# A change to a kernel

A Trainium2 kernel in Tile. Each change is traced through the code before it is run; then its result is given, and at the end why.

## The inputs

From the reference program:

~~~python
D_MODEL = 1024
BATCH = 1
SEQ = 2048
DEPTH = 2
GRID_W = 64
CTX_LEN = 256
HEAD_DIM = 64
MIX_WIDTH = D_MODEL
GROUP_WIDTH = MIX_WIDTH // 2
N_Q_HEADS = GROUP_WIDTH // HEAD_DIM
N_KV_HEADS = N_Q_HEADS // 4
KV_WIDTH = N_KV_HEADS * HEAD_DIM
HYENA_WIDTH = GROUP_WIDTH
HYENA_ORDER = 2
HYENA_SHORT_CONV = 3
HYENA_EMB = 33
HYENA_HIDDEN = 64
HYENA_DECAY_TARGET = 1e-2
HYENA_SHORT_DECAY_PCT = 0.3
HYENA_LONG_DECAY_PCT = 1.5
Q_BLOCK = 128
WINDOW = 128
NA_ROWS = 8
NA_COLS = 16
ROPE_THETA = 10000.0
EPS = 1e-6
NEG_INF = -1e30
N_EVEN = (DEPTH + 1) // 2
N_ODD = DEPTH // 2
EVEN_SPLITS = (GROUP_WIDTH, KV_WIDTH, KV_WIDTH, (HYENA_ORDER + 1) * HYENA_WIDTH, GROUP_WIDTH, HYENA_WIDTH)
ODD_SPLITS = (GROUP_WIDTH, KV_WIDTH, KV_WIDTH, GROUP_WIDTH, GROUP_WIDTH, GROUP_WIDTH, GROUP_WIDTH, GROUP_WIDTH)
IN_WIDTH = sum(EVEN_SPLITS)
kernel_name = "hybrid_flow_backbone"
_drawn_inputs = setup_inputs
def setup_inputs(seed: int = 0) -> dict:
    key = jax.random.key(seed)
    keys = iter(jax.random.split(key, 32))
    def nrm(shape, std):
        return std * jax.random.normal(next(keys), shape, jnp.float32)
    n_filter_out = HYENA_ORDER * 2 * HYENA_WIDTH
    n_hy_in = (HYENA_ORDER + 1) * HYENA_WIDTH
    return {
        'x': nrm((BATCH, SEQ, D_MODEL), 1.0),
        'c': nrm((BATCH, D_MODEL), 1.0),
        'ctx': nrm((BATCH, CTX_LEN, D_MODEL), 1.0),
        'c_ctx': nrm((D_MODEL,), 1.0),
        'norm_g': 1.0 + nrm((DEPTH, D_MODEL), 0.1),
        'w_ada': nrm((DEPTH, D_MODEL, 3 * D_MODEL), D_MODEL ** -0.5),
        'b_ada': nrm((DEPTH, 3 * D_MODEL), 0.01),
        'w_in': nrm((DEPTH, D_MODEL, IN_WIDTH), D_MODEL ** -0.5),
        'w_out': nrm((DEPTH, MIX_WIDTH, D_MODEL), MIX_WIDTH ** -0.5),
        'glob_q_norm': 1.0 + nrm((N_EVEN, HEAD_DIM), 0.1),
        'glob_k_norm': 1.0 + nrm((N_EVEN, HEAD_DIM), 0.1),
        'hy_conv_w': nrm((N_EVEN, HYENA_SHORT_CONV, n_hy_in), HYENA_SHORT_CONV ** -0.5),
        'hy_conv_b': nrm((N_EVEN, n_hy_in), 0.01),
        'hy_w1': nrm((N_EVEN, HYENA_EMB, HYENA_HIDDEN), HYENA_EMB ** -0.5),
        'hy_b1': nrm((N_EVEN, HYENA_HIDDEN), 0.01),
        'hy_w2': nrm((N_EVEN, HYENA_HIDDEN, HYENA_HIDDEN), HYENA_HIDDEN ** -0.5),
        'hy_b2': nrm((N_EVEN, HYENA_HIDDEN), 0.01),
        'hy_freq': 1.0 + nrm((N_EVEN, HYENA_HIDDEN), 0.1),
        'hy_w3': nrm((N_EVEN, HYENA_HIDDEN, n_filter_out), HYENA_HIDDEN ** -0.5),
        'hy_skip': nrm((N_EVEN, HYENA_ORDER, HYENA_WIDTH), 0.5),
        'win_q_norm': 1.0 + nrm((N_ODD, HEAD_DIM), 0.1),
        'win_k_norm': 1.0 + nrm((N_ODD, HEAD_DIM), 0.1),
        'win_sink': nrm((N_ODD, N_Q_HEADS), 0.5),
        'nat_q_norm': 1.0 + nrm((N_ODD, HEAD_DIM), 0.1),
        'nat_k_norm': 1.0 + nrm((N_ODD, HEAD_DIM), 0.1),
        'nat_rpb': nrm((N_ODD, N_Q_HEADS, 2 * NA_ROWS - 1, 2 * NA_COLS - 1), 0.1),
    }
def setup_inputs(seed=0):
    import zlib
    import numpy as np
    out = dict(_drawn_inputs(seed))
    spreads = {}
    factors = {'ctx': 8.0,
     'glob_q_norm': 8.0,
     'glob_k_norm': 8.0,
     'win_q_norm': 8.0,
     'win_k_norm': 21.414,
     'win_sink': 8.0,
     'nat_q_norm': 8.0,
     'nat_k_norm': 8.0,
     'nat_rpb': 200.0}
    for name, (base, spread) in spreads.items():
        noise = np.random.default_rng([zlib.crc32(name.encode()), seed]).standard_normal(out[name].shape)
        drawn = base * np.exp(spread * noise) if base else spread * noise
        out[name] = jnp.asarray(drawn.astype(out[name].dtype))
    for name, factor in factors.items():
        out[name] = (out[name] * factor).astype(out[name].dtype)
    return out
~~~

## The kernel

This version passes the check below. Parts that the changes do not touch are left out, as marked.

~~~python
import math
from contextlib import ExitStack
import numpy as np
import concourse.bass as bass
from concourse import mybir
from concourse.masks import make_identity
F32 = mybir.dt.float32
BF16 = mybir.dt.bfloat16
F32R = mybir.dt.float32r
AF = mybir.ActivationFunctionType
ALU = mybir.AluOpType
AX = mybir.AxisListType
PSUM = bass.MemoryType.PSUM
DRAM = bass.MemoryType.DRAM
P = 128
# ... lines 16 to 25 left out
def flow_kernel(tc, I, C, out):
    nc = tc.nc
    with ExitStack() as ctx:
        kern(ctx, tc, nc, I, C, out)
def kern(ctx, tc, nc, I, C, out):
    cp = ctx.enter_context(tc.tile_pool(name="cp", bufs=1))
    dr = ctx.enter_context(tc.tile_pool(name="dr", bufs=1, space=DRAM))
    V, S, G, T = nc.vector, nc.scalar, nc.gpsimd, nc.tensor
# ... lines 34 to 47 left out
    S.activation(th, cc, AF.Tanh, scale=0.5)
    V.scalar_tensor_tensor(out=th, in0=th, scalar=1.0, in1=cc, op0=ALU.add, op1=ALU.mult)
    for j in range(2):
        V.tensor_scalar(out=sil[:, :, j], in0=th[:, j, :], scalar1=0.5, scalar2=None, op0=ALU.mult)
# ... lines 52 to 72 left out
    def ada_mods(layer, sb, tag, nb, ps, tags, ngc, pa):
# ... lines 74 to 82 left out
        for cd in range(2):
            V.scalar_tensor_tensor(out=gs[:, 1, cd, :], in0=gs[:, 1, cd, :], scalar=1.0, in1=ngc, op0=ALU.add, op1=ALU.mult)
        mods[layer] = gs
    def ada_gates(layer, pa):
        modM[layer] = M = cp.tile([64, 512], F32, tag=f"modM{layer}", name=f"modM{layer}")
        S.copy(M, pa[0:64, :])
    def rsqrt(sb, y, v, w, tag, bufs=2):
        S.activation(y, v, AF.Sqrt)
        V.reciprocal(y, y)
        t = sb.tile([P, w], F32, tag=tag, name="rsq", bufs=bufs)[:y.shape[0], :y.shape[1]]
        V.tensor_tensor(out=t, in0=v, in1=y, op=ALU.mult)
        V.tensor_tensor(out=t, in0=t, in1=y, op=ALU.mult)
        V.tensor_scalar(out=t, in0=t, scalar1=-0.5, scalar2=1.5, op0=ALU.mult, op1=ALU.add)
        V.tensor_tensor(out=y, in0=y, in1=t, op=ALU.mult)
    def cmul(sb, Y, pX, pH, real0, nb=2):
        cmul_h(Y, cmul_x(sb, pX, nb), pH, real0)
    def cmul_x(sb, pX, nb):
        lo, hi = slice(0, 64), slice(64, P)
        X = sb.tile([P, 512], F32, tag="cmX", name="cmX", bufs=nb)
        A = sb.tile([P, 512], F32, tag="cmt", name="cmt", bufs=nb)
        S.copy(A, pX)
        S.copy(X[lo], pX[hi])
        S.copy(X[hi], pX[lo])
        return A, X
    def cmul_h(Y, AX_, pH, real0):
        lo, hi = slice(0, 64), slice(64, P)
        A, X = AX_
        V.tensor_tensor(out=A, in0=pH, in1=A, op=ALU.mult)
        V.tensor_tensor(out=X, in0=pH, in1=X, op=ALU.mult)
        V.tensor_tensor(out=Y[lo], in0=A[lo], in1=A[hi], op=ALU.subtract)
        V.tensor_tensor(out=Y[hi], in0=X[lo], in1=X[hi], op=ALU.add)
# ... lines 114 to 125 left out
    XA = dr.tile([2, 64, 64, 512], F32, tag="XA", name="XA")
    XC = dr.tile([2, 32, 2, 64, 512], F32, tag="XC", name="XC")
# ... lines 128 to 135 left out
    def qk_evac(sb, pst, ps, nh, tt, dst, rt, npt, r0):
# ... lines 137 to 140 left out
        V.tensor_reduce(out=ss[:, :nh], in_=sq[:, :n].rearrange("p (h d) -> p h d", d=64), axis=AX.X, op=ALU.add)
        V.tensor_scalar(out=ss[:, :nh], in0=ss[:, :nh], scalar1=1.0 / 64, scalar2=EPS, op0=ALU.mult, op1=ALU.add)
# ... lines 143 to 147 left out
        V.tensor_tensor(out=x3, in0=p3, in1=rs[:, :nh].unsqueeze(2).to_broadcast([P, nh, 64]), op=ALU.mult)
# ... lines 149 to 151 left out
        if rp is not None and tt < 16:
            G.tensor_tensor(out=x3, in0=x3, in1=gr.unsqueeze(1).to_broadcast([P, nh, 64]), op=ALU.mult)
            t2 = sb.tile([P, 512], F32, tag="t2", name=f"t2{tt}", bufs=1)
            xs = xn[:, :n].rearrange("p (h a b) -> p h a b", b=2, a=32)[:, :, :, ::-1]
            G.tensor_tensor(out=t2[:, :n].rearrange("p (h a b) -> p h a b", b=2, a=32), in0=xs,
                            in1=rp[:, 1, tt - r0, :].rearrange("p (a b) -> p a b", b=2).unsqueeze(1).to_broadcast([P, nh, 32, 2]), op=ALU.mult)
            V.tensor_tensor(out=q3, in0=x3, in1=rp[:, 0, tt - r0, :].unsqueeze(1).to_broadcast([P, nh, 64]), op=ALU.mult)
            G.tensor_tensor(out=qn[:, :n], in0=qn[:, :n], in1=t2[:, :n], op=ALU.add)
# ... lines 160 to 167 left out
        for b in range(2):
            pb = pt[64 * b:64 * b + 64, :np_, :]
            S.copy(tv[0:64, b, :np_, :], pb)
            V.tensor_tensor(out=tv[64:P, b, :np_, :], in0=pb, in1=tv[0:64, b, :np_, :].bitcast(F32), op=ALU.subtract)
        nc.sync.dma_start(dst.rearrange("h p t -> p h t"), tq[:, :nh, :].bitcast(F32))
    def mm3(*jobs):
        for kt in range(8):
            for ps, a, b in jobs:
# ... lines 176 to 181 left out
    def load_w(src, n):
        his, los = [], []
        slots = [r for r in rings for _ in range(r[2])]
        raw = rings[0][0] if raws[0] is None else raws[0]
        m = 512 // n
        for kt in range(0, 8, m):
# ... lines 188 to 193 left out
            S.copy(hi, w)
            G.tensor_tensor(out=lo, in0=w, in1=hi.bitcast(F32), op=ALU.subtract)
# ... lines 196 to 199 left out
    class Proj:
        def load_rope(self):
# ... lines 202 to 204 left out
            nc.sync.dma_start(self.rp[:, :, :n, :], C['rope'][:, :, t0:t0 + n, :])
        def __init__(self, layer, rg, hp, sb, lp, ps, npt, mms):
            self.layer, self.rg, self.hp, self.sb, self.lp, self.ps, self.npt = layer, rg, hp, sb, lp, ps, npt
            self.mms = [m for m in mms for _ in range(m[2])]
# ... lines 209 to 226 left out
        def stats(self, blk, xs):
# ... lines 228 to 232 left out
            V.tensor_scalar(out=ssq[:, :nt], in0=ssq[:, :nt], scalar1=1.0 / 1024, scalar2=EPS, op0=ALU.mult, op1=ALU.add)
# ... lines 234 to 237 left out
        def norm(self, blk, xs):
            gs, (cd, t0, n, j) = mods[self.layer], blk
            hi, lo = self.hT[j]
            for kt in range(8):
# ... lines 242 to 248 left out
                V.tensor_tensor(out=lo[:, kt, :], in0=h, in1=hi[:, kt, :].bitcast(F32), op=ALU.subtract)
        def blocks(self, cx):
            return [b for b in self.g if cx or not b[0]]
        def rows(self, f0, nf, cx, ev):
            wl = load_w(I['w_in'][self.layer][:, f0:f0 + nf], nf)
            todo = [(j, i * P, (16 if cd else t0 // P) + i) for cd, t0, n, j in self.blocks(cx) for i in range(n // P)]
            for k in range(0, len(todo), 1):
# ... lines 256 to 258 left out
                for ps, j, off, tt in out:
                    ev(ps, tt)
        def cols(self, f0, gate, dst, cx):
            sb = self.rg
            wl = load_w(I['w_in'][self.layer][:, f0:f0 + 512], 512)
            for cd, t0, n, j in self.blocks(cx):
                gt = 2048 if cd else t0
                for ft in range(4):
# ... lines 267 to 271 left out
                    if gate:
                        S.activation(o[:, :n], ps[:, :n], AF.Tanh, scale=0.5)
                        V.scalar_tensor_tensor(out=o[:, :n], in0=o[:, :n], scalar=1.0, in1=ps[:, :n], op0=ALU.add, op1=ALU.mult)
# ... lines 275 to 280 left out
        def ev_v(self, dst):
            def f(ps, tt):
                vt = self.rg.tile([P, 512], F32, tag="bo", name="vt", bufs=3)
                S.copy(vt, ps)
                nc.sync.dma_start(dst[tt], vt)
            return f
        def ev_kv(self, gain, dk, dv):
            gr = self.gain(gain)
            def f(ps, tt):
                qk_evac(self.sb, self.ps, ps[:, 0:128], 2, tt, dk[:, :, tt * P:(tt + 1) * P], (self.rp, gr), self.npt, self.r0)
                vt = self.sb.tile([P, P], F32, tag="vt", name="vt", bufs=2)
                S.copy(vt, ps[:, 128:256])
                nc.sync.dma_start(dv[tt], vt)
            return f
    def finish_y(sb, y, ft, t0, n, yT=yT, tags=("yhi", "ylo"), bufs=2, eng=None):
        hi = sb.tile([P, 512], F32R, tag=tags[0], name="yhi", bufs=bufs)
        lo = sb.tile([P, 512], F32R, tag=tags[1], name="ylo", bufs=bufs)
        S.copy(hi[:, :n], y)
        (eng or V).tensor_tensor(out=lo[:, :n], in0=y, in1=hi[:, :n].bitcast(F32), op=ALU.subtract)
# ... lines 300 to 302 left out
    def stack(dst, src):
        for i in range(2):
            S.copy(dst[i][half[i]], src[half[i]])
            V.tensor_tensor(out=dst[i][half[1 - i]], in0=src[half[i]], in1=dst[i][half[i]].bitcast(F32), op=ALU.subtract)
    SC = 7
    def scr(sb, nm):
        return sb.tile([P, 512], F32, tag="s", name=nm, bufs=SC)
    def sine(sb, dst, ps, b, fr, n):
        a = scr(sb, "sna")[:, :n]
        k = scr(sb, "snk")[:, :n]
        V.tensor_scalar(out=a, in0=ps, scalar1=b, scalar2=fr, op0=ALU.add, op1=ALU.mult)
        V.tensor_scalar(out=k, in0=a, scalar1=1.0 / PI2, scalar2=MAGIC, op0=ALU.mult, op1=ALU.add)
        V.tensor_scalar(out=k, in0=k, scalar1=MAGIC, scalar2=None, op0=ALU.subtract)
        for c in (PIA, PIB):
            V.scalar_tensor_tensor(out=a, in0=k, scalar=-c, in1=a, op0=ALU.mult, op1=ALU.add)
        V.tensor_scalar(out=a, in0=a, scalar1=3.1415925, scalar2=-3.1415925, op0=ALU.min, op1=ALU.max)
# ... lines 319 to 321 left out
    def filter_loads(sb, ztiles):
        zf, ld = {}, []
        D = dict(zf=zf)
        def add(nm, t, *pairs):
# ... lines 326 to 334 left out
        feats(256, C['zfc'], 0)
        t = new("w1", 33, 64)
        add("w1", t, (t, I['hy_w1'][0]))
        t = new("pc", P, 3)
        add("pc", t, *[(t[:, i:i + 1], twice(I[nm][0], 1, [[1, 1]])) for i, nm in enumerate(('hy_b1', 'hy_b2', 'hy_freq'))])
        t = new("w2", P, 64)
        add("w2", t, (t, twice(I['hy_w2'][0], 64, [[1, 64]])))
        for c in range(0, 2048, 512):
            feats(2048, C['zf'], c)
        t = new("dl", P, 512)
        add("dl", t, (t, bcast_rows(C['delta'][0], P)))
        t = new("dscc", P, 4)
        add("dscc", t, (t, C['dscc']))
# ... lines 348 to 354 left out
        add("dsc", t, (t, C['dsc']))
        D["dA"] = t = scr(sb, "dA")[:, 0:P]
        ld.append(lambda t=t: nc.sync.dma_start(t, C['dftAf']))
        return D, ld
    rc = [cp.tile([P, 2, 4], F32, tag=f"rc{i}", name=f"rc{i}") for i in range(2)]
    def filters(sb, ps, D):
# ... lines 361 to 363 left out
        def split(hi, lo, src):
            S.copy(hi, src)
            V.tensor_tensor(out=lo, in0=src, in1=hi.bitcast(F32), op=ALU.subtract)
# ... lines 367 to 371 left out
        hd, hc = new("hd", P, 2048, dt=F32), [new("st", P, 512, bufs=2 * 1)[:, 0:256] for _ in range(2)]
        diag = [[new(f"bd{i}{j}", P, 4, 2, 2, 32) for j in range(2)] for i in range(2)]
        for t in diag[0] + diag[1]:
            G.memset(t.bitcast(F32), 0.0)
# ... lines 376 to 392 left out
        def taps(nq, mm, dcol, behind, ctxt):
            acc = {}
            first = []
            wait = []
            for q in list(range(1, nq)) + [0]:
                dec = scr(sb, "dec")
                S.activation(dec, dl, AF.Exp, scale=dcol[:, q:q + 1])
                for o in range(2):
# ... lines 401 to 407 left out
                    if o not in acc:
                        acc[o] = sb.tile([P, 512], F32, tag=f"acc{o}", name=f"acc{o}")
                        V.tensor_copy(acc[o], sq)
                    else:
                        G.tensor_tensor(out=acc[o], in0=acc[o], in1=sq, op=ALU.add)
                    if not q:
                        first.append(tp)
# ... lines 415 to 420 left out
            for o in range(2):
                pt = ps.tile([P, 512], F32, tag="x", name="pss", bufs=3)
                for k in range(4):
                    T.matmul(pt[:, k:k + 1], acc[o][:, k * P:(k + 1) * P], ones[:, 0:1], start=True, stop=True)
                v = sb.tile([P, 4], F32, tag="ssv", name="ssv", bufs=2)
                V.tensor_scalar(out=v, in0=pt[:, 0:4], scalar1=EPS, scalar2=None, op0=ALU.add)
# ... lines 427 to 434 left out
                V.tensor_tensor(out=first[o][0:1, :], in0=first[o][0:1, :], in1=v, op=ALU.add)
                behind(o, 0, first[o])()
# ... lines 437 to 452 left out
        def emit_l(o, q, tp):
            st = [new("st", P, 512, bufs=2 * 1) for _ in range(2)]
            split(*st, tp)
            return lambda: stage_a(o, q, st)
        def stage_a(o, q, st):
            pA = ps.tile([P, 512], F32, tag="x", name="pA", bufs=3)
            for i, (x, y) in enumerate(three):
                T.matmul(pA, (dAh, dAl)[x], st[y], start=(i == 0), stop=(i == 2))
            ev = scr(sb, "fev")
            cnt[0] += 1
            if cnt[0] % 2:
                V.tensor_copy(ev, pA)
            else:
                S.copy(ev, pA)
            nc.sync.dma_start(fA[o, 2 * q:2 * q + 2].rearrange("j c d -> (j c) d"), ev)
# ... lines 468 to 479 left out
        V.tensor_scalar(out=w[:, 8:12, :], in0=w[:, 8:12, :], scalar1=0.5, scalar2=None, op0=ALU.mult)
        return w
    def sconv(u, k, n, t0, w, nat, prm):
# ... lines 483 to 486 left out
        V.scalar_tensor_tensor(out=prm, in0=nat(u[:, 0:n]), scalar=w[:, k, 0:1], in1=prm, op0=ALU.mult, op1=ALU.add)
        V.scalar_tensor_tensor(out=prm, in0=nat(u[:, 2:n + 2]), scalar=w[:, k, 2:3], in1=prm, op0=ALU.mult, op1=ALU.add)
    def quarters(dst, even, odd):
        V.tensor_tensor(out=dst[:, 0], in0=even[:, 0], in1=even[:, 1], op=ALU.add)
        V.tensor_tensor(out=dst[:, 1], in0=even[:, 0], in1=even[:, 1], op=ALU.subtract)
        return [[dst[:, 0]], [dst[:, 1]], [odd[:, 0], odd[:, 1]], [odd[:, 0], odd[:, 1]]]
    def ctx_hyena(sb, ps):
        w = conv_weights(1)
        zc = sb.tile([P, 3, 2, 512], F32, tag="zc", name="zc")
        for part in range(3):
# ... lines 497 to 502 left out
            for t in range(2):
# ... lines 504 to 506 left out
                S.copy(zc[:, part, t, :], pt.rearrange("p a b -> p (a b)"))
        src = zc[:, 0]
        for o in range(2):
# ... lines 510 to 513 left out
            V.tensor_tensor(out=even, in0=tpc[:, 0:2], in1=tpc[:, 2:4], op=ALU.add)
            odd = tpc[:, 0:2]
            V.tensor_tensor(out=odd, in0=odd, in1=tpc[:, 2:4], op=ALU.subtract)
            hs, xs = quarters(tpc[:, 2:4], even, odd), quarters(sb.tile([P, 2, 512], F32, tag="te", name="xe", bufs=1), src, src)
            for m in range(4):
                dF = sb.tile([P, 2, P], F32, tag="dF", name="dF", bufs=2)
                nc.sync.dma_start(dF, C['dftF'][:, :, m * P:(m + 1) * P])
# ... lines 521 to 527 left out
            zn = zc[:, 0]
            for t in range(2):
                dI = sb.tile([P, 4, P], F32, tag="dI", name="dI", bufs=2)
                nc.sync.dma_start(dI, C['dftI'][:, :, t * P:(t + 1) * P])
# ... lines 532 to 534 left out
                V.tensor_tensor(out=zn[:, t, :], in0=pY, in1=zc[:, o + 1, t, :], op=ALU.mult)
            src = zn
# ... lines 537 to 545 left out
    def first_stage(sb):
        dA = sb.tile([P, P], F32, tag="dA", name="dA")
        nc.sync.dma_start(dA, C['dftA'])
        hi = sb.tile([P, P], F32R, tag="dAh", name="dAh")
        lo = sb.tile([P, P], F32R, tag="dAl", name="dAl")
        S.copy(hi, dA)
        V.tensor_tensor(out=lo, in0=dA, in1=hi.bitcast(F32), op=ALU.subtract)
# ... lines 553 to 561 left out
    def latent_conv(sb, ps, pool2, ztile, etile):
        w = convw[0] = conv_weights(0)
        dA = first_stage(sb)[0]
        for part, ch in [(p, h) for p in range(2) for h in range(2)]:
            ucs = []
            for ct in (2 * ch, 2 * ch + 1):
                k = part * 4 + ct
                uc = sb.tile([P, 64, 32], F32, tag="uc", name="uc", bufs=4)
                for hf in range(2):
# ... lines 571 to 580 left out
                    for j in (0, 2):
                        V.scalar_tensor_tensor(out=prm, in0=v[j], scalar=w[:, k, j:j + 1], in1=prm, op0=ALU.mult, op1=ALU.add)
                ucs.append(uc.rearrange("p s n -> p (s n)"))
            cs = slice(256 * ch, 256 * ch + 256)
            for g in range(0, 16, 2):
# ... lines 586 to 592 left out
                if part == 1:
                    if g % 4 == 0:
                        zt = etile().rearrange("p (g c) -> p g c", c=256)
                    S.copy(zt[:, g % 4:g % 4 + 2, :], pt)
                    if g % 4:
                        nc.sync.dma_start(zD[g - 2:g + 2, :, cs].rearrange("g p c -> p g c"), zt)
                    continue
                zt = [ztile(g // 2 % 2).rearrange("p (g c) -> p g c", c=256) for _ in range(2)]
                stack(zt, pt)
                ev = etile().rearrange("p (h g c) -> p h g c", h=2, c=256)
                for h in range(2):
                    pA = ps.tile([P, 2, 256], F32, tag="x", name="hpA", bufs=3)
                    dA(pA, zt, h)
                    (S.copy if h else V.tensor_copy)(ev[:, h], pA)
                    nc.sync.dma_start(XA[0].rearrange("(g h j) r d -> h (j r) g d", h=2, j=2)[h, :, g:g + 2, cs], ev[:, h])
    def hyena_steps(sb, ps):
        dA = first_stage(sb)[1]
        dD = sb.tile([P, 64], F32, tag="hdD", name="hdD")
        nc.sync.dma_start(dD, C['dftD'])
        yb = sb.tile([P, 4, 2048], F32, tag="yb", name="yb")
# ... lines 613 to 632 stand in the diff
            if b == 3:
                G.memset(u[:, 513:514], 0.0)
            nc.sync.dma_start(u[:, lo - t0 + 1:hi - t0 + 1], u0[k, :, lo:hi])
            gt = sb.tile([P, 512], F32, tag="hz", name="hgt", bufs=2)
            nc.sync.dma_start(gt, g0[4 + ct, :, t0:t0 + 512])
            y = yb[:, ct, t0:t0 + 512]
            S.activation(y, u[:, 1:513], AF.Identity, bias=w[:, k, 3:4], scale=w[:, k, 1:2])
            for j in (0, 2):
                if j == 0:
                    V.scalar_tensor_tensor(out=y, in0=u[:, j:j + 512], scalar=w[:, k, j:j + 1], in1=y, op0=ALU.mult, op1=ALU.add)
                else:
                    t = sb.tile([P, 512], F32, tag="hzn", name="hx2", bufs=2)
                    S.activation(t, u[:, j:j + 512], AF.Copy, scale=w[:, k, j:j + 1])
                    G.tensor_tensor(out=y, in0=y, in1=t, op=ALU.add)
            G.tensor_tensor(out=y, in0=y, in1=gt, op=ALU.mult)
        def load_k(o, k2):
# ... lines 649 to 659 stand in the diff
            pC = bank("hpC")
# ... lines 661 to 667 stand in the diff
            D["X", o, k2] = cmul_x(sb, pX, 1)
        def forward_h(o, k2):
            pH = bank("hpH")
            T.matmul(pH, D["dB", o, k2 // 4][:, k2 % 4, :], D.pop(("in", o, k2))[1], start=True, stop=True)
            D["Y", o, k2] = Y = sb.tile([P, 512], F32, tag="hY", name="hY", bufs=3)
            cmul_h(Y, D.pop(("X", o, k2)), pH, k2 == 0)
            if o == 0 and k2 % 2:
                last_gate(*divmod(k2 // 2, 4))
        def load_g(o, g):
            if o == 0:
                xt = sb.tile([P, 512], F32, tag="hz", name="hx", bufs=2)
                nc.sync.dma_start(xt, zD[g])
                D["xt", g] = xt
# ... lines 681 to 687 stand in the diff
        def last(o, g):
            D["pD", o, g] = pD = bank("hpD")
            for h, di in enumerate(D.pop(("di", o, g))):
                T.matmul(pD[64 * h:64 * h + 64, :], dD, di, start=True, stop=True)
# ... lines 692 to 697 stand in the diff
        def after(o, g):
            zn = D.pop(("zn", o, g))
            if o == 0:
                stage_a(1, g, zn)
            else:
                pt = ps.tile([P, 4, P], F32, tag="h", name="hpt", bufs=HB)
                for ct in range(4):
                    T.transpose(pt[:, ct, :], zn[:, ct * P:(ct + 1) * P], ident)
                yv = yb.rearrange("p c (n g j) -> p g c j n", g=16, j=4)[:, g]
                V.tensor_tensor(out=yv, in0=pt.rearrange("p c (j n) -> p c j n", j=4), in1=yv, op=ALU.mult)
        def finish():
            for ct in range(4):
                for b in range(4):
                    finish_y(sb, yb[:, ct, b * 512:b * 512 + 512], 4 + ct, b * 512, 512, tags=("hev", "hev"), bufs=2, eng=(G, V)[(b + ct) % 2])
        steps = []
        for o in range(2):
            for k2 in range(32):
                early = [(lambda: None) if k2 < 2 else lambda o=o, k2=k2: inv(o, k2 - 2)]
                early += [lambda o=o, k2=k2: forward_x(o, k2), lambda o=o, k2=k2: forward_h(o, k2)]
                steps.append([[lambda o=o, k2=k2: load_k(o, k2)], early, []])
            steps.append([[], [lambda o=o: inv(o, 30), lambda: None, lambda o=o: inv(o, 31)], []])
            steps += [[[], [], []], [[], [], []]]
            for g in range(16):
                early = [] if g == 0 else [lambda o=o, g=g: after(o, g - 1)]
                steps.append([[lambda o=o, g=g: load_g(o, g)], early, [lambda o=o, g=g: last(o, g)]])
            steps.append([[], [lambda o=o: after(o, 15)], []])
            steps += [[[], [finish], []]] if o else [[[], [], []], [[], [], []]]
        return steps
    def glob_attn(sb, ps, hooks):
        K1 = [sb.tile([P, 2304], F32R, tag=f"K1{h}", name="K1") for h in range(2)]
        K2 = [sb.tile([65, 2304], F32R, tag=f"K2{h}", name="K2") for h in range(2)]
        vt = sb.tile([P, 18, P], F32, tag="V", name="V")
        def load_k(h):
            G.memset(K2[h][64:65].bitcast(F32), 1.0)
            for s in range(2):
                nc.sync.dma_start(K1[h][64 * s:64 * s + 64].bitcast(F32), qk0[8 + h, 0:64, :])
            nc.sync.dma_start(K2[h][0:64].bitcast(F32), qk0[8 + h, 64:128, :])
        CH = [(c, min(512, 2304 - c)) for c in range(0, 2304, 512)]
        def load_q(qb, hp):
            q1 = sb.tile([P, 2, 512], F32R, tag="Q1", name="Q1", bufs=3)
            q2 = sb.tile([65, 2, 512], F32R, tag="Q2", name="Q2", bufs=3)
            src = qk0[2 * hp:2 * hp + 2, :, qb * 512:qb * 512 + 512].rearrange("h p t -> p h t")
            nc.sync.dma_start(q1.bitcast(F32), src)
            nc.sync.dma_start(q2[0:64].bitcast(F32), src[0:64])
            mx = sb.tile([P, 8, 5], F32, tag="mx", name="mx", bufs=3)
            return q1, q2, mx
        def max_unit(hp, q, i):
            q1, q2, mx = q
# ... lines 746 to 748 left out
            pm = ps.tile([P, 512], F32, tag="m", name="pm", bufs=2)
            T.matmul(pm[:, :n], q1[:, h, qt * P:(qt + 1) * P], K1[hp // 2][:, c0:c0 + n], start=True, stop=True)
            V.tensor_reduce(out=mx[:, u, c:c + 1], in_=pm[:, :n], axis=AX.X, op=ALU.max)
        def max_fin(q):
            q1, q2, mx = q
            nm = sb.tile([P, 8], F32, tag="nm", name="nm", bufs=2)
            V.tensor_reduce(out=nm, in_=mx, axis=AX.X, op=ALU.max, negate=True)
            pm = ps.tile([P, 512], F32, tag="m", name="pmt", bufs=2)
            T.transpose(pm[0:8, 0:P], nm, ident)
# ... lines 758 to 764 stand in the diff
        steps = [0]
        def max_step():
            u, k = divmod(steps[0], 41)
            if u >= 16:
                return
            steps[0] += 1
            if k == 0 and u:
                qs.append(load_q(*units[u]))
            if k < 40:
# ... lines 774 to 780 left out
                    nc.sync.dma_start(vt, v0.rearrange("t p d -> p t d"))
                    load_k(1)
        def scores(n, kt, h, pt):
            q1, q2, _ = qs[n]
            kv = units[n][1] // 2
            s = ps.tile([P, 512], F32, tag="s", name="pS", bufs=3)
            T.matmul(s, K1[kv][:, kt * P:(kt + 1) * P], q1[:, h, :], start=True, stop=False)
            T.matmul(s, K2[kv][:, kt * P:(kt + 1) * P], q2[:, h, :], start=False, stop=True)
            S.activation(pt[:, h, :], s, AF.Exp)
        def add(acc, kt, p):
# ... lines 791 to 801 stand in the diff
                T.matmul(po[64 * h:64 * h + 64, :], vt[:, kt, kv * 64:kv * 64 + 64], p[:, h, :], start=(kt == 0), stop=(kt == 17))
        def finish(n, yo, acc):
            qb, hp = units[n]
            gt = sb.tile([P, 512], F32, tag="agt", name="agt", bufs=1)
            nc.sync.dma_start(gt, g0[hp, :, qb * 512:qb * 512 + 512])
            pd = ps.tile([P, 512], F32, tag="m", name="pd", bufs=2)
# ... lines 808 to 814 stand in the diff
        batches = [(n, kt) for n in range(16) for kt in range(0, 18, 2)]
        nb = len(batches)
        acc, po, ended, last = {}, {}, {}, None
        total = 16 * 41
        def upto(b, share):
            due = min(total, int(41 + 14 + (b + share) * 41 / 9))
            while steps[0] < due:
                max_step()
        while steps[0] < 41:
            max_step()
        for b in range(nb + 3):
            first, early, late = hooks(b)
            for f in first:
                f()
            ptiles = []
            if b < nb:
                n, kt = batches[b]
                if kt == 0:
                    acc[n] = [None, None]
# ... lines 834 to 843 left out
            if last is not None:
# ... lines 845 to 849 left out
                if ks == 16:
                    yo = sb.tile([P, 512], F32, tag="yo", name="yo", bufs=2)
                    S.copy(yo, po.pop(m))
                    ended[b + 2] = m, yo
            if b in ended:
                m, yo = ended.pop(b)
                finish(m, yo, acc.pop(m)[1])
            for f in late:
                f()
            for i, p in enumerate(ptiles):
                add(acc[n], kt + i, p)
# ... lines 861 to 871 left out
    def gqa(A, load_q, k1, k2, vt, blocks, vblocks, mask, sink, G_, Y_):
        c0 = min(b[0] for b in blocks)
        nk = sum(b[2] for b in blocks)
        D = {}
        def scores(u):
            if u == 0:
                D["q"] = load_q()
                D["p"] = [A.p([P, 4, nk]) for _ in range(2)]
                D["den"] = A.sb.tile([P, 8], F32, tag="gden", name="gden", bufs=3)
                D["mx"] = A.sb.tile([P, 8], F32, tag="gmx", name="gmx", bufs=2)
            q1, q2 = D["q"]
            mx, den = D["mx"], D["den"]
            for g in (2 * u, 2 * u + 1):
                ss = [A.s("gs") for _ in range(2)]
# ... lines 886 to 888 left out
                for c, k0, n in blocks:
                    for kv in range(2):
                        r = slice(64 * kv, 64 * kv + 64)
                        T.matmul(ss[kv][:, c:c + n], q2[r, g, :], k2[r, k0:k0 + n], start=False, stop=True, skip_group_check=True)
                for kv in range(2):
# ... lines 894 to 897 left out
                    else:
                        V.tensor_tensor_reduce(out=p, in0=s, in1=mask, scale=1.0, scalar=sink[:, h:h + 1],
                                               op0=ALU.add, op1=ALU.min, accum_out=mx[:, h:h + 1])
                        S.activation(p, p, AF.Exp, bias=mx[:, h:h + 1], scale=-1.0, accum_out=den[:, h:h + 1])
            if sink is not None and u == 1:
                es = A.sb.tile([P, 8], F32, tag="ges", name="ges", bufs=2)
                V.tensor_tensor(out=es, in0=mx, in1=sink, op=ALU.subtract)
                S.activation(es, es, AF.Exp)
                V.tensor_tensor(out=den, in0=den, in1=es, op=ALU.add)
        def values():
            po = A.o("go")
            nv = len(vblocks)
            for i, kt in enumerate(vblocks):
                pT = []
                for kv in range(2):
# ... lines 913 to 916 left out
                    (V.tensor_copy if kv and i % 2 == 0 else S.copy)(t, pt)
# ... lines 918 to 926 left out
    def attn_norm(A, D):
        V.reciprocal(D["den"], D["den"])
        o = A.ao("ao")
        S.copy(o, D["po"])
        D["o"] = o
    def attn_out(A, D, order, parts):
        gt = A.gt("ggt")
        for sl, g, _ in parts:
# ... lines 935 to 939 left out
        V.scalar_tensor_tensor(out=gt, in0=pr, scalar=0.5, in1=gt, op0=ALU.mult, op1=ALU.mult)
        y = D["o"]
        G.tensor_tensor(out=y, in0=y, in1=gt, op=ALU.mult)
        hi, lo = A.hl("ahi", F32R), A.hl("alo", F32R)
        S.copy(hi, y)
        G.tensor_tensor(out=lo, in0=y, in1=hi.bitcast(F32), op=ALU.subtract)
        for sl, _, st in parts:
# ... lines 947 to 950 left out
    def ctx_attn(sb, ps):
        q1 = sb.tile([P, 8, 256], F32R, tag="q1", name="cq1")
        nc.sync.dma_start(q1.bitcast(F32), qk0[0:8, :, 2048:2304].rearrange("h p t -> p h t"))
        q2 = sb.tile([P, 4, 256], F32R, tag="q2", name="cq2")
        k1 = sb.tile([P, 2, 256], F32R, tag="k1", name="ck1")
        k2 = sb.tile([P, 256], F32R, tag="k2", name="ck2")
        for s in range(2):
            r = slice(64 * s, 64 * s + 64)
            nc.sync.dma_start(q2[r].bitcast(F32), qk0[4 * s:4 * s + 4, 0:64, 2048:2304].rearrange("h p t -> p h t"))
# ... lines 960 to 963 left out
        A = K()
        A.sb = sb
# ... lines 966 to 972 left out
        for t in range(2):
            tok = slice(2048 + t * P, 2048 + t * P + P)
            units += gqa(A, lambda t=t: (q1[:, :, t * P:(t + 1) * P], q2[:, :, t * P:(t + 1) * P]), k1, k2, vt, [(0, 0, 256)], [0, 1], None, None,
# ... lines 976 to 987 left out
    with stS as st:
        sb = st.enter_context(tc.tile_pool(name="s0", bufs=1, **L))
# ... lines 990 to 1015 left out
        with ExitStack() as s2:
# ... lines 1017 to 1019 left out
            def wt0(kt):
# ... lines 1021 to 1024 left out
                return [w0.tile([P, 512], F32R, tag=("whi", "wlo")[kt - 6], name="adaw", bufs=9).bitcast(F32) for _ in range(4)]
# ... lines 1026 to 1093 left out
    hy = stH.enter_context(tc.tile_pool(name="hy", bufs=1, **L))
    hyp = stH.enter_context(tc.tile_pool(name="hyp", bufs=1, space=PSUM, **L))
# ... lines 1096 to 1099 left out
    hsteps = hyena_steps(hy, hyp)
# ... lines 1101 to 1104 left out
    stR, stX, stT, stC, stA = (ExitStack() for _ in range(5))
# ... lines 1106 to 1114 left out
    def mm1(nm):
        slots = [m for m in mms for _ in range(m[2])]
# ... lines 1117 to 1120 left out
    def out_jobs(g, halves, xs=None, early=()):
# ... lines 1122 to 1126 left out
        def job(b, i, tt, mm):
# ... lines 1128 to 1161 left out
            V.tensor_tensor(out=x, in0=x, in1=t, op=ALU.add)
# ... lines 1163 to 1171 left out
    def window_keys():
        wm = aw.tile([P, 1152], F32, tag="wm", name="wm")
        nc.sync.dma_start(wm, C['wmask'])
        sk = aw.tile([P, 8], F32, tag="sk", name="sk")
        nc.sync.dma_start(sk, bcast_rows(I['win_sink'][0], P))
        V.tensor_scalar(out=sk, in0=sk, scalar1=-1.0, scalar2=None, op0=ALU.mult)
        wk1 = aw.tile([P, 2, 2304], F32R, tag="wk1", name="wk1")
        wk2 = aw.tile([P, 2304], F32R, tag="wk2", name="wk2")
        wvt = aw.tile([P, 18, P], F32, tag="wv", name="wv")
        for s in range(2):
            r = slice(64 * s, 64 * s + 64)
            nc.sync.dma_start(wk1[r].bitcast(F32), qk1[8:10, 0:64].rearrange("h p t -> p h t"))
            nc.sync.dma_start(wk2[r].bitcast(F32), qk1[8 + s, 64:P])
        nc.sync.dma_start(wvt, v1w.rearrange("t p d -> p t d"))
        return wm, sk, wk1, wk2, wvt
    xs = []
    jobs = out_jobs(0, (0, 1), xs) + out_jobs(1, (1,))
# ... lines 1189 to 1199 stand in the diff
    HB, PB = 2, 4
    with tc.manual_schedule(engines={mybir.EngineType.PE}):
        glob_attn(ga, gap, hooks)
    for j in jobs:
        j(lambda nm: O0["ps"].tile([P, 512], F32, tag="s2", name=nm, bufs=2))
    rg, xo = O0["rg"], O0["xo"]
    pl = K()
    pl.lp = xo
    pl.junk = xo, "lnj"
# ... lines 1209 to 1244 left out
    with ExitStack() as st:
        sb = st.enter_context(tc.tile_pool(name="at1", bufs=1, **Rt))
        ps = st.enter_context(tc.tile_pool(name="ats1", bufs=1, space=PSUM, **Rt))
        A = K()
        A.sb = sb
# ... lines 1250 to 1265 left out
        A.pT, A.pN, A.ao, A.gt, A.hl, A.q2 = small("whia", 4), small("wloa", 4), small("bo", 3), small("wraw", WR), small("whib", 4), small("wlob", 4)
        def window(qt):
            tok = slice(qt * P, qt * P + P)
            def load_q():
                q1 = aw.tile([P, 8, P], F32R, tag="wq1", name="wq1", bufs=2)
                nc.sync.dma_start(q1.bitcast(F32), qk1[0:8, :, tok].rearrange("h p t -> p h t"))
                q2 = A.q2("wq2", F32R)
                for s in range(2):
                    nc.sync.dma_start(q2[64 * s:64 * s + 64].bitcast(F32), qk1[4 * s:4 * s + 4, 0:64, tok].rearrange("h p t -> p h t"))
                return q1, q2
# ... lines 1276 to 1281 left out
        nc.sync.dma_start(nm, C['nmask'])
        def nat_head(hp):
            tbs = []
            for h in range(2):
                tb = sb.tile([P, 27, 64], F32, tag="tb", name="tb", bufs=2)
                V.memset(tb[:, 23:27, :], 0.0)
                for lo, hi, segs in ((0, 13, ((-6, 0, 13),)), (13, 23, ((7, 13, 1), (-4, 14, 9)))):
# ... lines 1289 to 1294 left out
                    G.tensor_tensor(out=tb[:, lo:hi, :], in0=nm[:, lo * 64:hi * 64].rearrange("p (e k) -> p e k", k=64), in1=raw[:, :, ::-1], op=ALU.subtract)
# ... lines 1296 to 1308 left out
        def nat_block(hp, qb):
            D = {}
            def scores(j):
                if j == 0:
# ... lines 1313 to 1317 left out
                    q2 = A.q2("nq2", F32R).rearrange("p a b -> p (a b)")
                    for h in range(2):
                        nc.sync.dma_start(q2[64 * h:64 * h + 64].bitcast(F32), qk1[10 + 2 * hp + h, 0:64, tk])
                    D["q"] = q1, q2
                    D["den"] = sb.tile([P, 8], F32, tag="nden", name="nden", bufs=3)
                tbs, k1, k2, vt = heads[hp]
                q1, q2 = D["q"]
# ... lines 1325 to 1327 left out
                elif r >= 28:
# ... lines 1329 to 1334 left out
                ss = [A.s("ns") for _ in range(2)]
# ... lines 1336 to 1340 left out
                for c, kk, n in cols:
                    for h in range(2):
                        rw = slice(64 * h, 64 * h + 64)
                        T.matmul(ss[h][:, c:c + n], q2[rw, qs], k2[rw, kk:kk + n], start=False, stop=True, skip_group_check=True)
                for h in range(2):
# ... lines 1346 to 1349 left out
                    if nl == 576:
                        V.tensor_tensor_reduce(out=p, in0=s[:, c0:1024], in1=tbs[h][:, tcol:tcol + 832], scale=1.0, scalar=1e30,
                                               op0=ALU.add, op1=ALU.min, accum_out=mx[:, 1:2])
                        S.activation(p, p, AF.Exp, bias=mx[:, 1:2], scale=-1.0, accum_out=dn)
                    else:
                        V.tensor_reduce(out=mx[:, 0:1], in_=s[:, 768:1024], axis=AX.X, op=ALU.min)
                        V.tensor_tensor_reduce(out=p[:, :nl], in0=s[:, c0:768], in1=tbs[h][:, tcol:tcol + nl], scale=1.0, scalar=mx[:, 0:1],
                                               op0=ALU.add, op1=ALU.min, accum_out=mx[:, 1:2])
                        S.activation(p[:, nl:nl + 256], s[:, 768:1024], AF.Exp, bias=mx[:, 1:2], scale=-1.0, accum_out=mx[:, 2:3])
                        S.activation(p[:, :nl], p[:, :nl], AF.Exp, bias=mx[:, 1:2], scale=-1.0, accum_out=mx[:, 3:4])
                        V.tensor_tensor(out=dn, in0=mx[:, 2:3], in1=mx[:, 3:4], op=ALU.add)
                    D[u] = (p, [(i * P, min(P, nl - i * P), kr // 2 + i) for i in range((nl + P - 1) // P)] + [(nl, P, 16), (nl + P, P, 17)])
            def values(j):
# ... lines 1363 to 1365 left out
                for i0 in range(0, len(kts), 4):
# ... lines 1367 to 1370 left out
                    for h in range(2):
# ... lines 1372 to 1376 left out
                        (V.tensor_copy if h == 1 else S.copy)(pT[:, a:b, :], pt[:, a:b, :])
# ... lines 1378 to 1413 left out
    with ExitStack() as st:
        ps = st.enter_context(tc.tile_pool(name="ops1", bufs=1, space=PSUM, **Rt))
        sb, gl, wl = O["sb"], O["gl"], O["w"]
        rings[:] = [(rg, "a", 4), (rg, "b", 4)]
        wl.append(load_w(I['w_out'][1][:, 512:1024], 512))
        for tt in range(16):
# ... lines 1420 to 1424 left out
            for b in range(2):
# ... lines 1426 to 1430 left out
                V.tensor_tensor(out=xt[:, c], in0=xt[:, c], in1=t, op=ALU.add)
# ... lines 1432 to 1442 left out
def make_consts():
    C = {}
# ... lines 1445 to 1451 left out
    C['rope'] = np.stack([cx, sx], 0).astype(np.float32).reshape(2, 16, 128, 64).transpose(2, 0, 1, 3).copy()
    q, j, n1 = np.meshgrid(np.arange(32), np.arange(2), np.arange(32), indexing='ij')
    m = (64 * n1 + 2 * q + j).reshape(-1)
    C['zf'] = np.stack([hyena_feats(2048, m), hyena_feats(2048, 2048 - m)], 1).copy()
    m = np.arange(256)
    C['zfc'] = np.stack([hyena_feats(256, m), hyena_feats(256, 256 - m)], 1).copy()
    lo, hi = math.log(1e-2) / 1.5, math.log(1e-2) / 0.3
    C['delta'] = np.abs(np.linspace(lo, hi, 512, dtype=np.float32))[None, :].copy()
# ... lines 1460 to 1467 left out
    C['dsc'] = dscale(2048, nn)
    nn = 128 * np.arange(4)[None, :] + p[:, None]
    C['dscc'] = dscale(256, nn)
    def compA(n1):
        W = np.zeros((len(n1), 64))
        for k2 in range(32):
# ... lines 1474 to 1477 left out
    A = np.zeros((2, 2, 32, 2, 64))
# ... lines 1479 to 1481 left out
    C['dftA'] = A.reshape(128, 128).astype(np.float32)
    C['dftAf'] = np.kron(np.eye(2), compA(np.arange(64))).astype(np.float32)
    n2 = np.arange(64)
# ... lines 1485 to 1488 left out
    for k2 in range(1, 32):
        ph = 2 * np.pi * np.outer(n2, k2 + 64 * k1) / N
# ... lines 1491 to 1498 left out
    pa = 2 * np.pi * np.outer(n2, ka) / N
    pb = 2 * np.pi * np.outer(n2, kb) / N
    B[0, :64, :32], B[0, 64:, 32:64] = np.cos(pa), np.cos(pb)
    B[0, :64, 64:96], B[0, 64:, 96:128] = -np.sin(pa), -np.sin(pb)
    B[0, :64, 64] = np.cos(np.pi * n2)
# ... lines 1504 to 1506 left out
    Cc[0, 64, :64] = np.cos(np.pi * n2)
# ... lines 1508 to 1510 left out
    C['dftB'] = B.transpose(1, 0, 2).astype(np.float32).copy()
    C['dftC'] = Cc.transpose(1, 0, 2).astype(np.float32).copy()
    Dm = np.zeros((64, 32))
    n1 = np.arange(32)
    for k2 in range(32):
# ... lines 1516 to 1518 left out
    D = np.zeros((2, 64, 2, 32))
    for jj in range(2):
        D[jj, :, jj, :] = Dm
    C['dftD'] = D.reshape(128, 64).astype(np.float32)
# ... lines 1523 to 1530 left out
    C['wmask'] = Wm
# ... lines 1532 to 1534 left out
    nm = np.broadcast_to(cm[None, :, None, :], (2, 64, 23, 64)).copy()
    nm[1, :, 14] = -1e30
    nm[0, :, 22] = -1e30
    C['nmask'] = -nm.reshape(128, 23 * 64).astype(np.float32)
# ... lines 1539 to 1545 left out
    C['dftF'] = F.reshape(2, 128, 512).transpose(1, 0, 2).astype(np.float32).copy()
    I = np.zeros((4, 2, 64, 256))
# ... lines 1548 to 1551 left out
    C['dftI'] = (I / 512).reshape(4, 128, 256).transpose(1, 0, 2).astype(np.float32).copy()
    return C
# ... lines 1554 to 1557 left out
def kernel(**inputs):
# ... lines 1559 to 1562 left out
    arrays, I, C = {}, {}, {}
    for name in _INS:
        a = np.ascontiguousarray(inputs[name])
        arrays[f"in_{name}_dram"] = a
        I[name] = nc.dram_tensor(f"in_{name}_dram", a.shape, mybir.dt.from_np(a.dtype), kind="ExternalInput").ap()
    for name, a in make_consts().items():
        arrays[f"in_{name}_const"] = a
        C[name] = nc.dram_tensor(f"in_{name}_const", a.shape, mybir.dt.from_np(a.dtype), kind="ExternalInput").ap()
    out = nc.dram_tensor("out_0_dram", (1, 2048, 1024), F32, kind="ExternalOutput").ap()
    with tile.TileContext(nc, schedule_with_timeline_sim=True) as tc:
        flow_kernel(tc, I, C, out)
    r = run_bass_kernel_spmd(nc, [arrays], core_ids=[0])
    return r.results[0]["out_0_dram"]
~~~

## The check

Each version is built for the chip and then run in the instruction-level simulator with its race detector on. The run must end, and the outputs must be finite and agree with the reference within bounds. A version can fail by a data race, a semaphore race, a deadlock, NaN or inf, wrong values, a read of memory that it has not written, or a refusal by the build. The simulator fills memory that was never written with NaN and refuses most reads of bytes that still belong to an earlier tile. Tile gives a tile its slot at its first write; tiles of one tag take their slots in the order in which the code first writes them, while other ready work may be reordered; a deadlock over slots is found when the kernel is built.

## Change 1, to the kernel above

~~~diff
--- before.py
+++ after.py
@@ -613,20 +613,17 @@
         D = {}
         def bank(nm):
             return ps.tile([P, 512], F32, tag="h", name=nm, bufs=HB)
-        def stage_a(o, g, z):
-            zt = [sb.tile([P, 512], F32R, tag="hst", name="hst", bufs=2) for _ in range(2)]
-            S.copy(zt[0], z)
-            V.tensor_tensor(out=zt[1], in0=z, in1=zt[0].bitcast(F32), op=ALU.subtract)
+        def stage_a(o, g, zt):
             pA = [bank("hpA") for _ in range(2)]
             dA(pA, zt)
             for h in range(2):
                 ev = sb.tile([P, 512], F32, tag="hev", name="hev", bufs=2)
                 S.copy(ev, pA[h])
                 n2 = 4 * g + 2 * h
-                nc.scalar.dma_start(XA[o, n2:n2 + 2].rearrange("j c d -> (j c) d"), ev)
+                nc.gpsimd.dma_start(XA[o, n2:n2 + 2].rearrange("j c d -> (j c) d"), ev)
         def last_gate(ct, b):
             w, k, t0 = convw[0], 8 + ct, 512 * b
-            u = sb.tile([P, 514], F32, tag="hdi", name="hu", bufs=4)
+            u = sb.tile([P, 514], F32, tag="hu", name="hu", bufs=2)
             lo, hi = max(t0 - 1, 0), min(t0 + 513, 2048)
             if b == 0:
                 G.memset(u[:, 0:1], 0.0)
@@ -649,11 +646,12 @@
             if k2 % 4 == 0:
                 D["dB", o, k2 // 4] = dB = sb.tile([P, 4, P], F32, tag="hdB", name="hdB", bufs=2)
                 nc.sync.dma_start(dB, C['dftB'][:, k2:k2 + 4, :])
+            if k2 % 4 == 1:
                 D["dC", o, k2 // 4] = dC = sb.tile([P, 4, P], F32, tag="hdC", name="hdC", bufs=2)
-                nc.sync.dma_start(dC, C['dftC'][:, k2:k2 + 4, :])
-            xb = sb.tile([P, 512], F32, tag="hxb", name="hxb", bufs=3)
+                nc.sync.dma_start(dC, C['dftC'][:, k2 - 1:k2 + 3, :])
+            xb = sb.tile([P, 512], F32, tag="hxb", name="hxb", bufs=4)
             nc.sync.dma_start(xb, XA[o, :, 2 * k2:2 * k2 + 2, :].rearrange("n r c -> r n c"))
-            fb = sb.tile([P, 512], F32, tag="hfb", name="hfb", bufs=3)
+            fb = sb.tile([P, 512], F32, tag="hfb", name="hfb", bufs=4)
             nc.sync.dma_start(fb, fA[o, :, 2 * k2:2 * k2 + 2, :].rearrange("n r c -> r n c"))
             D["in", o, k2] = xb, fb
         def inv(o, k2):
@@ -661,7 +659,7 @@
             T.matmul(pC, D["dC", o, k2 // 4][:, k2 % 4, :], D.pop(("Y", o, k2)), start=True, stop=True)
             ev = sb.tile([P, 512], F32, tag="hev", name="hevc", bufs=2)
             S.copy(ev, pC)
-            nc.scalar.dma_start(XC[o, k2].rearrange("r n c -> (r n) c"), ev)
+            nc.gpsimd.dma_start(XC[o, k2].rearrange("r n c -> (r n) c"), ev)
         def forward_x(o, k2):
             pX = bank("hpX")
             T.matmul(pX, D["dB", o, k2 // 4][:, k2 % 4, :], D["in", o, k2][0], start=True, stop=True)
@@ -681,7 +679,7 @@
             dis = []
             for h in range(2):
                 n2 = 4 * g + 2 * h
-                di = sb.tile([P, 514], F32, tag="hdi", name="hdi", bufs=4)[:, :512]
+                di = sb.tile([P, 512], F32, tag=("hxb", "hfb")[h], name="hdi", bufs=4)
                 nc.sync.dma_start(di, XC[o, :, :, n2:n2 + 2, :].rearrange("k r n c -> n (k r) c"))
                 dis.append(di)
             D["di", o, g] = dis
@@ -692,6 +690,10 @@
             zn = sb.tile([P, 512], F32, tag="hzn", name="hzn", bufs=2)
             if o == 0:
                 V.tensor_tensor(out=zn, in0=pD, in1=D.pop(("xt", g)), op=ALU.mult)
+                zt = [sb.tile([P, 512], F32R, tag="hst", name="hst", bufs=2) for _ in range(2)]
+                S.copy(zt[0], zn)
+                V.tensor_tensor(out=zt[1], in0=zn, in1=zt[0].bitcast(F32), op=ALU.subtract)
+                zn = zt
             else:
                 (S.copy if g % 2 else V.tensor_copy)(zn, pD)
             D["zn", o, g] = zn
@@ -758,7 +760,7 @@
             mr = sb.tile([8, P], F32R, tag="mr", name="mr", bufs=2)
             V.tensor_copy(mr, pm[0:8, 0:P])
             for h in range(2):
-                nc.sync.dma_start(q2[64:65, h, :].bitcast(F32), mr[4 * h:4 * h + 4, :].bitcast(F32))
+                nc.gpsimd.dma_start(q2[64:65, h, :].bitcast(F32), mr[4 * h:4 * h + 4, :].bitcast(F32))
         units = [(qb, hp) for qb in range(4) for hp in range(4)]
         qs = [load_q(*units[0])]
         load_k(0)
@@ -791,11 +793,14 @@
             e = int(kt % 6 != 0)
             if acc[e] is None:
                 acc[e] = sb.tile([P, 2, 512], F32, tag=f"pacc{e}", name=f"pacc{e}", bufs=1 + e)
-                (G if e else V).tensor_copy(acc[e], p)
+                for h in range(2):
+                    (G if e else V).tensor_copy(acc[e][:, h], p[:, h])
             else:
-                (G if e else V).tensor_tensor(out=acc[e], in0=acc[e], in1=p, op=ALU.add)
+                for h in range(2):
+                    (G if e else V).tensor_tensor(out=acc[e][:, h], in0=acc[e][:, h], in1=p[:, h], op=ALU.add)
             if kt == 17:
-                G.tensor_tensor(out=acc[1], in0=acc[0], in1=acc[1], op=ALU.add)
+                for h in range(2):
+                    G.tensor_tensor(out=acc[1][:, h], in0=acc[0][:, h], in1=acc[1][:, h], op=ALU.add)
         def values(n, kt, p, po):
             kv = units[n][1] // 2
             for h in range(2):
@@ -808,7 +813,8 @@
             for h in range(2):
                 T.matmul(pd[64 * h:64 * h + 64, :], ones[:, 0:64], acc[:, h, :], start=True, stop=True)
             rec = sb.tile([P, 512], F32, tag="rec", name="rec", bufs=1)
-            V.reciprocal(rec, pd)
+            for i in range(0, 512, 128):
+                V.reciprocal(rec[:, i:i + 128], pd[:, i:i + 128])
             V.tensor_tensor(out=rec, in0=rec, in1=gt, op=ALU.mult)
             V.scalar_tensor_tensor(out=yo, in0=yo, scalar=0.5, in1=rec, op0=ALU.mult, op1=ALU.mult)
             finish_y(sb, yo, hp, qb * 512, 512, bufs=1)
@@ -1189,11 +1195,11 @@
     NH = len(hsteps)
     def hooks(b):
         if b < NH:
-            first = [f for s in (hsteps[:3] if b == 0 else hsteps[b + 2:b + 3]) for f in s[0]]
+            first = [f for s in (hsteps[:4] if b == 0 else hsteps[b + 3:b + 4]) for f in s[0]]
             return first, hsteps[b][1], hsteps[b][2]
         if b == NH:
             out_pools()
-        elif b >= NH + 3 and jobs:
+        elif b >= NH + 10 and jobs:
             j = jobs.pop(0)
             return [], [lambda: j(lambda nm: O0["ps"].tile([P, 512], F32, tag="s2", name=nm, bufs=2))], []
         return [], [], []
~~~

### Trace

1. Hunks in order.
 - `stage_a` takes an already split `zt`; its XA store moves from the scalar to the gpsimd queue.
 - `last_gate` moves `u` from tag "hdi" to tag "hu", 2 slots of 514 floats.
 - `load_k` loads dC at `k2 % 4 == 1`; "hxb" and "hfb" go from 3 to 4 slots.
 - `inv` stores XC through gpsimd.
 - `load_g` puts `di` in tags "hxb"/"hfb"; tag "hdi" disappears.
 - `last` makes the hi/lo pair in tag "hst" for o == 0.
 - `max_fin` sends the row of `q2` through gpsimd.
 - `add` and the end of attention split their operations by halves; the reciprocal goes in four pieces.
 - `hooks` loads three steps ahead instead of two; jobs start at NH + 10.

2. `stage_a` and `last`. Does `after` hand over the right object? For o == 0, `last` ends with `zn = zt` and `D["zn", o, g] = zn`; `after` pops it and calls `stage_a(1, g, zn)`, which does `dA(pA, zt)`. The old function made the same two F32R tiles, by the same copy and subtract, so the operands and dtypes agree. Tag "hst" has 2 slots, one pair: the pair for g is written in `last(0, g)` at late of step 35+g, and read by `after(0, g)` in early of step 36+g, before `last(0, g+1)` in that step's late. A slot is asked for only after its reader is in the code. For o == 1 the else branch leaves a plain tile, which `T.transpose` reads. This closes.

3. Queue moves. The stores `nc.gpsimd.dma_start(XA[...], ev)` and the XC ones copy F32 to F32, so no cast is involved. The Trainium skill's DMA page says DMAs on one engine are not ordered except by the completion semaphore; Tile draws that from the traced accesses in code order. So code order decides each RAW edge, which makes the order of the hooks important in step 6.

4. Slots of dB, dC, hxb, hfb with distance 3. dB of group q is loaded at b = 4q-3; its slot's former holder q-2 is last read by forward at b = 4q-5. For q = 2: loaded at b = 5, last reader at b = 3. dC of group q is loaded with k2 = 4q+1, so b = 4q-2; the holder q-2 is last read by `inv(4q-5)` at b = 4q-3. For q = 2: loaded at b = 6, last reader inv(3) at b = 5. First use of dC group q is inv(4q) at b = 4q+2, after its load. The slice `k2 - 1:k2 + 3` is 4q to 4q+4, and the key `k2 // 4` is q. For hxb, k2 = 4 is loaded at b = 1, and its slot's holder k2 = 0 is read at b = 0. Middle trip: k2 = 19 at b = 16 takes the slot of k2 = 15, read at b = 15. No slot wait turns on itself.

5. `di` in "hxb"/"hfb": shape [P, 512] F32 as the tag's. Load of g = 0 takes the slots after k2 = 31, i.e. those of k2 = 28, read at b = 28. `last(o, g)` reads both at step 35+g (o = 0), and load g+4 comes at step 36+g. The slots close. "hu" is written by the memsets at the edges and the DMA, as "hdi" was; `last_gate` reads columns 0 to 513. Growth is nil.

6. The distance itself: does every load still follow the stores whose bytes it reads? Step list for o = 0: indices 0 to 31 are k2, index 32 is `[[], [inv(30), None, inv(31)], []]`, 33 and 34 are empty, 35 to 50 are g = 0 to 15, 51 is `after(o, 15)`, 52 and 53 are empty, 54 starts o = 1. The diff leaves these lines alone. In the main loop, `first, early, late = hooks(b)` is followed at once by `for f in first: f()`; early comes later.
 At b = 32 the new `hsteps[b + 3:b + 4]` gives step 35, so `load_g(0, 0)` is traced first. It reads `XC[o, :, :, n2:n2 + 2, :]`, all 32 values of k. Writers: `inv(o, k2)` stores `XC[o, k2]`; inv(29) was at b = 31, while inv(30) and inv(31) are in early of b = 32. Thus XC[0, 30] and XC[0, 31] are read before their only store in code order. Tile makes that a WAR edge: the store waits for the read. Under the old distance, step 35 was loaded at b = 33, after both stores; two empty steps were just enough.

7. Could an earlier writer have filled those rows? XC is `dr.tile([2, 32, 2, 64, 512])`, and `inv` is the printed store to it; index o = 0 is used once. The rows hold nothing the kernel wrote.

8. The same at the second turn. Step 54 is loaded at b = 51, where early is `after(0, 15)`, whose `stage_a(1, 15, ...)` stores XA[1, 60:64]. `load_k(1, 0)` reads `XA[o, :, 0:2, :]`, all n, before it. A second instance. For o = 1 the g steps begin at 89 and load at b = 86, the step of inv(1, 30): a third.

9. The rest. The half splits in `add` write `acc[e][:, 0]` and `[:, 1]`, the whole tile, with SBUF operands on gpsimd. The four reciprocal pieces cover columns 0 to 511 of `pd` on the vector engine, which may read PSUM. `mr` to `q2` keeps the same bytes and dtype. NH + 10 only delays jobs; any leftovers would run in `for j in jobs` after attention.

10. Weighing. Slots, space and operands close. The read of XC[0, 30:32] at b = 32 precedes its store on every schedule, since Tile preserves that code order as a dependency. Memory never written holds NaN, which would also travel into `last`; the first event is the read itself. The forecast is a failure by reading unwritten memory, with NaN as its visible alternative.

Verdict before the run: it reads memory that it has not written, or goes out of bounds (chance of passing: 4 in 100).

### Result

The version produced NaN or inf.

~~~text
NonfiniteError: XC_87 has 4096 nan elements, 6.25%
~~~

## Trying a fix

Step 6 found this. The first load's XC view spans 32·2·2·512 = 65536 elements; unwritten rows k = 30, 31 give 2·2·2·512 = 4096, the message's 6.25%. Both gaps, including step 8's XA turn, need a third empty step; the loop over `o` covers both turns.

~~~diff
--- before.py
+++ after.py
@@ -719,10 +719,10 @@
                 steps.append([[lambda o=o, k2=k2: load_k(o, k2)], early, []])
             steps.append([[], [lambda o=o: inv(o, 30), lambda: None, lambda o=o: inv(o, 31)], []])
-            steps += [[[], [], []], [[], [], []]]
+            steps += [[[], [], []], [[], [], []], [[], [], []]]
             for g in range(16):
                 early = [] if g == 0 else [lambda o=o, g=g: after(o, g - 1)]
                 steps.append([[lambda o=o, g=g: load_g(o, g)], early, [lambda o=o, g=g: last(o, g)]])
             steps.append([[], [lambda o=o: after(o, 15)], []])
-            steps += [[[], [finish], []]] if o else [[[], [], []], [[], [], []]]
+            steps += [[[], [finish], []]] if o else [[[], [], []], [[], [], []], [[], [], []]]
         return steps
     def glob_attn(sb, ps, hooks):
~~~

The inverse stores end at step 32 and `load_g(0, 0)` is now traced at 33; `after(0, 15)` is at 52 and `load_k(1, 0)` at 53. For o = 1 the numbers are 88 and 89. NH grows from 107 to 110, so jobs start at 120 of 147. No tile grows. The remaining risk is a hidden second fault in slots or in left-out lines. Chance of passing: 88 in 100.

The patched version passed the check.

The pass confirms that the patched step list closes the NaN in `XC_87` and that the rest of the change stands in the simulator; the patched version was not run on a chip. The two hunks were not run apart. The patch cures the fault and keeps the loading distance of three. It gives up three rows of the schedule: jobs may start from b = 120 instead of 117. No further place shows in the printed lines.

## Why change 1 failed

The rule comes from Tile's tracing: dependencies follow code order, so a store written after a read of the same bytes becomes one that waits for that read. Before the change, the distance of two with two empty steps loaded step 35 at b = 33, after both stores. A chip would be harmed too (not run): the read precedes the only store of those rows, so whatever DRAM held would enter the transform.

The trace in hindsight. The forecast was right in its cause, but its verdict named an unwritten or out-of-bounds read, where the run reported NaN, which step 10 had named as the alternative. Step 6 decided it, with XC rows 30 and 31 at b = 32.

The share in the message fits the view of that one read, so the NaN was most likely reported there, before it travelled into `last`.

The second and third places of step 8 do lie in the failing code, but no run showed them, since the first stopped it. The patched version has none of the three: o = 1 starts at step 56, loaded at b = 53 after `after(0, 15)` at b = 52, and its g = 0 is step 92, loaded at b = 89 after the `inv` step 88.

The message does not speak of the slot checks, but the run reached the simulator, so the build found no deadlock over slots, and the patched version keeps the same tags and slot counts.

To carry over. When a change lengthens a prefetch distance over a step list, recount the empty steps between each phase's last store to a DRAM scratch tile and the next phase's first load, because Tile orders the two by code order.
